# A change to a kernel

A Trainium2 kernel in raw Bass. Each change is traced through the code before it is run; then its result is given, and at the end why.

## The inputs

From the reference program:

~~~python
D_MODEL = 1024
BATCH = 1
SEQ = 256
DEPTH = 2
HEAD_DIM = 64
SWA_HEADS = 6
SWA_KV_HEADS = 2
SWA_WINDOW = 128
SWA_BLOCK = 128
SSD_HEADS = 6
SSD_HEAD_DIM = 64
SSD_D_INNER = SSD_HEADS * SSD_HEAD_DIM
SSD_GROUPS = 2
SSD_STATE = 64
SSD_CONV = 5
SSD_CHUNK = 128
DIFF_HEADS = 4
DIFF_QK_DIM = 32
DIFF_V_DIM = 2 * DIFF_QK_DIM
DIFF_Q_BLOCK = 128
N_ALIBI_HEADS = SWA_HEADS + DIFF_HEADS
A_Q_DIM = SWA_HEADS * HEAD_DIM
A_KV_DIM = SWA_KV_HEADS * HEAD_DIM
SSD_BC_DIM = SSD_GROUPS * SSD_STATE
SSD_CONV_DIM = SSD_D_INNER + 2 * SSD_BC_DIM
SSD_DT_DIM = 2 * SSD_HEADS
DIFF_QK_WIDTH = DIFF_HEADS * 2 * DIFF_QK_DIM
DIFF_V_WIDTH = DIFF_HEADS * DIFF_V_DIM
D_IN = A_Q_DIM + 2 * A_KV_DIM + SSD_D_INNER + SSD_CONV_DIM + SSD_DT_DIM + 2 * DIFF_QK_WIDTH + DIFF_V_WIDTH
D_MIX = A_Q_DIM + SSD_D_INNER + DIFF_V_WIDTH
N_EXPERT_GROUPS = 4
EXPERTS_PER_GROUP = 8
N_EXPERTS = N_EXPERT_GROUPS * EXPERTS_PER_GROUP
EXPERT_TOP_K = 2
D_FF_EXPERT = 512
NORM_EPS = 1e-6
~~~

The reference program's inputs, by name, type and shape:

~~~text
x: float32 [1, 256, 1024]
attn_norm_w: float32 [2, 1024]
w_in: float32 [2, 1024, 2444]
swa_sink: float32 [2, 6]
ssd_conv_w: float32 [2, 5, 640]
ssd_conv_b: float32 [2, 640]
ssd_dt_bias: float32 [2, 2, 6]
ssd_a_log: float32 [2, 2, 6]
ssd_d: float32 [2, 6]
ssd_norm_w: float32 [2, 384]
diff_lambda: float32 [2, 4, 32]
diff_subln_w: float32 [2, 64]
w_out: float32 [2, 1024, 1024]
ffn_norm_w: float32 [2, 1024]
w_router_group: float32 [2, 1024, 4]
b_router_group: float32 [2, 4]
w_router_expert: float32 [2, 1024, 32]
b_router_expert: float32 [2, 32]
w_gate: float32 [2, 32, 1024, 512]
w_up: float32 [2, 32, 1024, 512]
w_down: float32 [2, 32, 512, 1024]
final_norm_w: float32 [1024]
~~~

## The kernel

This version passes the check below. Parts that the changes do not touch are left out, as marked.

~~~python
import math
from contextlib import ExitStack
import concourse.bass as bass
from concourse import mybir
ALU = mybir.AluOpType
ACT = mybir.ActivationFunctionType
AX_X = mybir.AxisListType.X
F32 = mybir.dt.float32
BF16 = mybir.dt.bfloat16
I32 = mybir.dt.int32
P = 128
DEPTH, SEQ, D = 2, 256, 1024
TT = SEQ // P
KC = D // P
EPS = 1e-6
NEG = -1e30
A_H, A_KV, A_D = 6, 2, 64
REP = A_H // A_KV
WINDOW = 128
S_H, S_P, S_N, S_G, TAPS = 6, 64, 64, 2, 5
S_IN = S_H * S_P
S_REP = S_H // S_G
C_H, C_QK, C_V = 4, 32, 64
A_Q, A_K = A_H * A_D, A_KV * A_D
S_CONV = S_IN + 2 * S_G * S_N
CC = S_CONV // P
O_AQ = 0
O_AK = O_AQ + A_Q
O_AV = O_AK + A_K
O_Z = O_AV + A_K
O_XBC = O_Z + S_IN
O_DT = O_XBC + S_CONV
O_CQ = O_DT + 2 * S_H
O_CK = O_CQ + 2 * C_H * C_QK
O_CV = O_CK + 2 * C_H * C_QK
D_IN = O_CV + C_H * C_V
D_MIX = A_Q + S_IN + C_H * C_V
MC = D_MIX // P
SLOPE = [2.0 ** (-8.0 * (i + 1) / (A_H + C_H)) for i in range(A_H + C_H)]
A_SCALE, C_SCALE = A_D ** -0.5, C_QK ** -0.5
W_IN_PIECES = [(O_XBC, 512), (O_XBC + 512, O_CK - O_XBC - 512), (O_AQ, O_AV), (O_AV, O_XBC - O_AV), (O_CK, D_IN - O_CK)]
W_OUT_PIECES = [(0, 512), (512, 512)]
PIECES = len(W_IN_PIECES) + len(W_OUT_PIECES)
PW = 512
NG, EPG = 4, 8
NE = NG * EPG
FF = 512
FC = FF // P
SLOTS = 32
NQ = P // SLOTS
GQ, DQ = FF // NQ, D // NQ
EXTRA = 16
PAIRS = NE // 2
K_AN, K_FN, K_CW, K_CB = 0, KC, 2 * KC, 2 * KC + CC * TAPS
NCOL = K_CB + CC
R_SN = 0
R_SL = R_SN + S_IN
R_D = R_SL + C_V
R_DTB = R_D + S_H
R_AL = R_DTB + 2 * S_H
R_SK = R_AL + 2 * S_H
R_LP = R_SK + A_H
R_LI = R_LP + 4 * C_QK
R_RB = R_LI + 2
NROW = R_RB + NG + NE
# ... lines 66 to 86 left out
STEPS = mixer_steps()
ON_PE = {"xT", "xbc", "dt", "cq", "aq", "ak", "cum", "xs", "cb", "row", "sc", "y", "vz", "pT", "ck", "cv", "oa", "od",
         "yT", "cT", "out", "acc", "fT", "lg", "rank", "ov1", "ov2"}
ON_DVE = {"sq", "xn", "par", "lam", "dt", "dta", "conv", "silu", "cum", "xdt", "row", "sc", "nm", "y", "zs", "ybn", "ycn", "out", "sq2",
          "lg", "route", "rank", "ov1", "ov2"}
ON_ACT = {"sq", "xn", "par", "lam", "dta", "silu", "row", "sc", "vz", "zs", "pT", "ck", "cv", "oa", "od", "yT", "cT", "cq",
          "aq", "ak", "xs", "cb", "sq2", "xn2", "route"}
def shared(step):
    return step[0] in ("xT", "xbc", "fT")
def on(engine, step):
    if engine == "pe":
        return step[0] in ON_PE
    if shared(step):
        return (step[1] % 2 == 0) == (engine == "act")
    return step[0] in (ON_DVE if engine == "dve" else ON_ACT)
COUNT = {e: {} for e in ("pe", "act", "dve")}
# ... lines 103 to 106 left out
LAST_USE = [("xbc", 3), ("cq", 1), ("ak",), ("vz", 1), ("cv",)]
BANKS = 8
PE_STEPS = list(COUNT["pe"])
BANK = {}
# ... lines 111 to 117 left out
def reader(step):
    if shared(step):
        return "act" if step[1] % 2 == 0 else "dve"
    return "dve" if step[0] in ("dt", "cum", "sc", "y", "out", "lg", "rank", "ov1", "ov2") else "act"
def build_encoder(nc, x_in, cols, rows, w_in, w_out, w_router, w_gate, w_up, w_down, final_w, out):
    with ExitStack() as ctx:
        def sem(name):
            return ctx.enter_context(nc.semaphore(name))
        base = [-(-nc.sbuf_base // 64) * 64]
        def sb(name, shape, dt=F32, at=None):
            size = math.prod(shape[1:]) * (2 if dt == BF16 else 4)
            here = at[0] if at is not None else base[0]
            t = nc.alloc_sbuf_tensor_at(name, shape, dt, offset=here)
            (at if at is not None else base)[0] = here + -(-size // 64) * 64
            return t
        x = sb("x", [P, TT, D])
        ring = [sb(f"ring{i}", [P, KC * FF]) for i in range(6)]
# ... lines 135 to 138 left out
        ident = sb("ident", [P, P])
# ... lines 140 to 142 left out
        before = sb("before", [P, P])
# ... lines 144 to 147 left out
        iota = sb("iota", [P, SEQ])
# ... lines 149 to 165 left out
        PAD = SEQ + TAPS - 1
# ... lines 167 to 171 left out
        E = [sb(f"E{i}", [P, 3, P], at=q) for i in range(2)]
# ... lines 173 to 191 left out
        m2 = [arena]
        xh = sb("xh", [P, TT, D], at=m2)
        hT2 = sb("hT2", [P, KC, SEQ], at=m2)
        st2 = sb("st2", [P, 8], at=m2)
        fnw = sb("fnw", [P, KC], at=m2)
# ... lines 197 to 200 left out
        ta = sb("ta", [P, TT, NE], at=m2)
        oh = sb("oh", [P, 2, TT, NE], at=m2)
        sel = sb("sel", [P, TT, NE], at=m2)
        R = sb("R", [P, TT, NE + 1], at=m2)
        W = sb("W", [P, TT, NE + 1], at=m2)
        cnt = sb("cnt", [NE, 12 + EXTRA], at=m2)
        ovd = sb("ovd", [EXTRA, 2, NE], at=m2)
        ovv = sb("ovv", [EXTRA, 2], at=m2)
        Pb = [sb(f"Pb{i}", [P, TT, SLOTS], at=m2) for i in range(2)]
        Pw = [sb(f"Pw{i}", [P, TT, NQ, SLOTS], at=m2) for i in range(2)]
        PwT = [sb(f"PwT{i}", [P, TT, P], at=m2) for i in range(2)]
        xg = [sb(f"xg{i}", [P, KC, SLOTS], at=m2) for i in range(2)]
        eg = sb("eg", [P, GQ], at=m2)
        sg = sb("sg", [P, GQ], at=m2)
        gu = sb("gu", [P, GQ], at=m2)
        actv = sb("actv", [P, GQ], at=m2)
        actT = sb("actT", [P, P], at=m2)
        ysb = sb("ysb", [P, DQ], at=m2)
        m3 = [m2[0]]
        fw = sb("fw", [P, D], at=m3)
        fin = sb("fin", [P, TT, D], at=m3)
        assert max(m[0], m2[0], m3[0]) <= nc.sbuf_usable_end, (m[0], m2[0], m3[0], nc.sbuf_usable_end)
        ps = [ctx.enter_context(nc.psum_tensor(f"ps{i}", [P, 512], F32)) for i in range(BANKS)]
        b_prep, b_gate, b_up, b_y = ps[4], ps[5], ps[6], ps[7]
# ... lines 225 to 227 left out
        slot_ready = [sem(f"slot_ready{i}") for i in range(6)]
        waits_passed = sem("waits_passed")
        names = ("prep_ready", "prep_mm", "prep_copied", "gate_mm", "up_mm", "exp_ready", "act_ready", "actT_mm",
                 "actT_copied", "down_mm", "y_copied", "combined")
        M = {n: sem(n) for n in names}
        V = {n: sem("extra_" + n) for n in names}
        extra_loaded = [sem(f"extra_loaded{i}") for i in range(3)]
        sums_read_dve, sums_read_act = sem("sums_read_dve"), sem("sums_read_act")
        final_act, final_dve, fw_loaded, stored = sem("final_act"), sem("final_dve"), sem("fw_loaded"), sem("stored")
        NCONST = 25
        from_one = [*done.values(), *M.values(), *V.values(), sums_read_dve, sums_read_act]
        def nth(li, who, step):
            return 1 + li * len(COUNT[who]) + COUNT[who][step]
        def piece_slot(n):
            return n % 2, (PIECES + 1 - n % 2) // 2
        def extras(eng):
            n = eng.value_load(items[0:1, 2 * EXTRA:2 * EXTRA + 1], min_val=0, max_val=EXTRA)
            before_n = eng.value_load(items[0:1, 2 * EXTRA + 1:2 * EXTRA + 2], min_val=0, max_val=DEPTH * EXTRA)
            return n, before_n
        def extra_item(eng, j):
            e = eng.value_load(items[0:1, bass.ds(j, 1)], min_val=0, max_val=NE - 1)
            r = eng.value_load(items[0:1, bass.ds(j + EXTRA, 1)], min_val=0, max_val=SEQ - SLOTS)
            return e, r
        block = ctx.enter_context(nc.Block())
        @block.sync
        def _(sp_):
# ... lines 254 to 258 left out
            def load_matrix(i, ge, at, signal):
                if i < 2:
                    src = (gate_v, up_v)[i][bass.ds(ge, 1), :, :].rearrange("o p n -> p (o n)")
                    sp_.dma_start(at[:, :], src).then_inc(signal, 16)
                else:
                    src = down_v[bass.ds(ge, 1), :, :, :].rearrange("o p c d -> p (o c) d")
                    sp_.dma_start(at[:, :].rearrange("p (c d) -> p c d", c=FC), src).then_inc(signal, 16)
            freed = (M["gate_mm"], M["up_mm"], M["down_mm"])
            def load_first(li, u, i):
                sp_.wait_ge(freed[i], 1 + li * NE)
                load_matrix(i, li * NE + u, ring[3 * u + i], slot_ready[3 * u + i])
            with sp_.Fori(0, DEPTH) as li:
                def load_piece(n):
                    if n >= 2:
                        sp_.wait_ge(done["pe"], nth(li, "pe", LAST_USE[n - 2]))
                        sp_.sem_inc(waits_passed, 1)
                    src, (c0, w) = ((w_in, W_IN_PIECES[n]) if n < len(W_IN_PIECES)
                                    else (w_out, W_OUT_PIECES[n - len(W_IN_PIECES)]))
                    s, _ = piece_slot(n)
                    v = src[bass.ds(li, 1), :, c0:c0 + w].rearrange("o (k p) n -> p (o k) n", p=P)
                    sp_.dma_start(wm[s][:, :, 0:w], v).then_inc(piece_ready[s], 16)
# ... lines 280 to 283 left out
                load_piece(0)
                sp_.dma_start(colp[:, :], cols[bass.ds(li, 1), :, :].rearrange("o p n -> p (o n)")).then_inc(params_ready, 16)
                sp_.dma_start(rowp[:, :], rows[bass.ds(li, 1), :].rearrange("o n -> (o n)").partition_broadcast(P)
                              ).then_inc(params_ready, 16)
# ... lines 288 to 291 left out
                    load_first(li, (n - 2) // 3, (n - 2) % 3)
                    load_piece(n)
                load_first(li, 1, 2)
                with sp_.Fori(1, PAIRS) as p:
                    for u in range(2):
                        for i in range(3):
                            sp_.wait_ge(freed[i], 1 + li * NE + p * 2 + u - 1)
                            load_matrix(i, li * NE + p * 2 + u, ring[3 * u + i], slot_ready[3 * u + i])
                sp_.wait_ge(done["dve"], nth(li, "dve", ("ov2",)))
                sp_.sem_inc(waits_passed, 1)
                n, prev = extras(sp_)
                with sp_.If(n > 0):
                    sp_.wait_ge(M["combined"], 1 + (li + 1) * NE)
                    sp_.sem_inc(waits_passed, 1)
                    with sp_.Fori(0, n) as j:
                        sp_.wait_ge(V["combined"], 1 + prev + j)
                        sp_.sem_inc(waits_passed, 1)
                        e, _ = extra_item(sp_, j)
                        for i in range(3):
                            load_matrix(i, li * NE + e, ring[i], extra_loaded[i])
                    sp_.wait_ge(V["combined"], 1 + prev + n)
                    sp_.sem_inc(waits_passed, 1)
            sp_.wait_ge(sums_read_dve, 1 + DEPTH)
# ... lines 315 to 322 left out
        def _(pool):
            g = nc.gpsimd
            n = [0]
            def put(ins):
                n[0] += 1
                ins.then_inc(consts_ready, 1)
            def sync():
                pool.wait_ge(consts_ready, n[0])
            for signal in from_one:
                pool.sem_inc(signal, 1)
            put(g.memset(ident[:, :], 0.0))
            for t in (upto, since, before, ones):
                put(g.memset(t[:, :], 1.0))
            put(g.memset(smask[:, :, :], 0.0))
            put(g.memset(prior[:, :], 0.0))
            put(g.iota(dist[:, :], pattern=[[-1, TT * P + P]], base=P, channel_multiplier=1,
                       allow_small_or_imprecise_dtypes=True))
            put(g.iota(iota[:, :], pattern=[[1, SEQ]], base=0, channel_multiplier=0,
                       allow_small_or_imprecise_dtypes=True))
            put(g.iota(tie[:, :], pattern=[[-1, NE]], base=64, channel_multiplier=0,
                       allow_small_or_imprecise_dtypes=True))
            put(g.iota(jcol[:, 0:1], pattern=[[0, 1]], base=0, channel_multiplier=1,
                       allow_small_or_imprecise_dtypes=True))
            put(g.iota(jcol[:, 1:2], pattern=[[0, 1]], base=SLOTS, channel_multiplier=SLOTS,
                       allow_small_or_imprecise_dtypes=True))
            sync()
            row = [[1, P]]
            back = [[-1, P]]
            put(g.affine_select(out=ident[:, :], in_=ident[:, :], compare_op=ALU.not_equal, fill=1.0, base=0,
                                pattern=back, channel_multiplier=1))
            put(g.affine_select(out=upto[:, :], in_=upto[:, :], compare_op=ALU.is_ge, fill=0.0, base=0,
                                pattern=row, channel_multiplier=-1))
            put(g.affine_select(out=since[:, :], in_=since[:, :], compare_op=ALU.is_ge, fill=0.0, base=0,
                                pattern=back, channel_multiplier=1))
            put(g.affine_select(out=before[:, :], in_=before[:, :], compare_op=ALU.is_ge, fill=0.0, base=-1,
                                pattern=row, channel_multiplier=-1))
            put(g.affine_select(out=smask[:, 0, :], in_=smask[:, 0, :], compare_op=ALU.is_ge, fill=NEG, base=0,
                                pattern=row, channel_multiplier=-1))
            put(g.affine_select(out=smask[:, 1, :], in_=smask[:, 1, :], compare_op=ALU.is_ge, fill=NEG, base=0,
                                pattern=back, channel_multiplier=1))
            put(g.tensor_scalar(distw[:, :], dist[:, :], -1.0, None, ALU.mult))
            sync()
            put(g.tensor_copy(identb[:, :], ident[:, :]))
            wide, ediw = [[-1, TT * P + P]], [[1, TT * P + P]]
            put(g.affine_select(out=distw[:, :], in_=distw[:, :], compare_op=ALU.is_ge, fill=0.0, base=P,
                                pattern=wide, channel_multiplier=1))
            put(g.affine_select(out=dist[:, :], in_=dist[:, :], compare_op=ALU.is_ge, fill=0.0, base=-P,
                                pattern=ediw, channel_multiplier=-1))
            sync()
            put(g.tensor_tensor(dist[:, :], dist[:, :], distw[:, :], ALU.add))
            sync()
            put(g.affine_select(out=distw[:, :], in_=dist[:, :], compare_op=ALU.is_ge, fill=NEG, base=P + WINDOW,
                                pattern=wide, channel_multiplier=1))
            sync()
            put(g.affine_select(out=distw[:, :], in_=distw[:, :], compare_op=ALU.is_ge, fill=NEG, base=WINDOW - P,
                                pattern=ediw, channel_multiplier=-1))
            assert n[0] == NCONST
        @block.tensor
        def _(pe):
            mm, tr = nc.tensor.matmul, nc.tensor.transpose
            pe.wait_ge(consts_ready, NCONST)
            def prep(S, b, n):
                pe.wait_ge(S["prep_ready"], 1 + n)
                for t in range(TT):
                    tr(b_prep[:, SEQ + t * P:SEQ + (t + 1) * P], Pw[b][:, t, :, :].rearrange("p a b -> p (a b)"), ident[:, :])
                for k in range(KC):
                    for t in range(TT):
                        last = mm(b_prep[:, k * SLOTS:(k + 1) * SLOTS], xh[:, t, k * P:(k + 1) * P], Pb[b][:, t, :],
                                  start=(t == 0), stop=(t == TT - 1))
                last.then_inc(S["prep_mm"], 1)
            def hidden(S, b, bank, w, name):
                wv = w[:, :].rearrange("p (k f) -> p k f", k=KC)
                for k in range(KC):
                    for j in range(NQ):
                        last = mm(bank[j * SLOTS:(j + 1) * SLOTS, 0:GQ], xg[b][:, k, :], wv[:, k, j * GQ:(j + 1) * GQ],
                                  start=(k == 0), stop=(k == KC - 1))
                last.then_inc(S[name], 1)
            def act_transpose(S, n):
                pe.wait_ge(S["act_ready"], 1 + n)
                tr(b_up[:, P:2 * P], actv[:, :], ident[:, :]).then_inc(S["actT_mm"], 1)
            def down(S, w):
                wv = w[:, :].rearrange("p (c d) -> p c d", c=FC)
                for c in range(FC):
                    for j in range(NQ):
                        last = mm(b_y[j * SLOTS:(j + 1) * SLOTS, 0:DQ], actT[:, c * SLOTS:(c + 1) * SLOTS],
                                  wv[:, c, j * DQ:(j + 1) * DQ], start=(c == 0), stop=(c == FC - 1))
                last.then_inc(S["down_mm"], 1)
            def combine(S, b, n):
                pe.wait_ge(S["y_copied"], 1 + n)
                for t in range(TT):
                    for j in range(NQ):
                        last = mm(ps[j][:, t * DQ:(t + 1) * DQ], PwT[b][j * SLOTS:(j + 1) * SLOTS, t, :],
                                  ysb[j * SLOTS:(j + 1) * SLOTS, :], start=False, stop=False, skip_group_check=True)
                last.then_inc(S["combined"], 1)
            with pe.Fori(0, DEPTH) as li:
                def piece(n):
                    s, uses = piece_slot(n)
                    pe.wait_ge(piece_ready[s], (li * uses + n // 2 + 1) * 16)
                    return wm[s]
                for s in STEPS:
# ... lines 423 to 568 left out
                            last = mm(bank[:, :], mixT[:, c, t * P:(t + 1) * P], w[:, c, :], start=(c == 0), stop=(c == MC - 1))
                    elif kind == "acc":
                        pe.wait_ge(done["dve"], nth(li, "dve", ("out", TT - 1, 1)))
                        for j in range(NQ):
                            last = mm(ps[j][:, :], ident[:, :], x[:, :, j * DQ:(j + 1) * DQ], start=True, stop=True)
                    elif kind == "fT":
                        if s[1] == 0:
                            pe.wait_ge(done["act"], nth(li, "act", ("xn2",)))
# ... lines 577 to 596 left out
                    elif kind == "ov1":
                        pe.wait_ge(done["dve"], nth(li, "dve", ("rank",)))
                        pe.sem_inc(waits_passed, 1)
                        mm(bank[0:EXTRA, 0:NE], cnt[:, 12:], upto[0:NE, 0:NE], start=True, stop=True)
# ... lines 601 to 605 left out
                            mm(bank[0:1, i * EXTRA:(i + 1) * EXTRA], ovv[:, i:i + 1], ident[0:EXTRA, 0:EXTRA], start=True, stop=True)
                        last = mm(bank[0:1, 2 * EXTRA:2 * EXTRA + 1], cnt[:, 12:13], ones[0:NE, 0:1], start=True, stop=True)
                    last.then_inc(done["pe"], 1)
                prep(M, 0, li * (NE + 1) + 1)
                with pe.Fori(0, PAIRS) as p:
                    for u in range(2):
                        e = li * NE + p * 2 + u + 1
                        turn = (li * PAIRS + p + 1) * 16
                        pe.wait_ge(M["prep_copied"], 1 + li * (NE + 1) + p * 2 + u + 1)
                        pe.wait_ge(slot_ready[3 * u], turn)
                        hidden(M, u, b_gate, ring[3 * u], "gate_mm")
                        pe.wait_ge(slot_ready[3 * u + 1], turn)
                        hidden(M, u, b_up, ring[3 * u + 1], "up_mm")
                        prep(M, 1 - u, li * (NE + 1) + p * 2 + u + 2)
                        act_transpose(M, e)
                        pe.wait_ge(slot_ready[3 * u + 2], turn)
                        pe.wait_ge(M["actT_copied"], 1 + e)
                        down(M, ring[3 * u + 2])
                        combine(M, u, e)
                pe.wait_ge(done["dve"], nth(li, "dve", ("ov2",)))
                pe.sem_inc(waits_passed, 1)
                n, prev = extras(pe)
                with pe.If(n > 0):
                    pe.wait_ge(M["prep_copied"], 1 + (li + 1) * (NE + 1))
                    pe.sem_inc(waits_passed, 1)
                    with pe.Fori(0, n) as j:
                        e = prev + j + 1
                        prep(V, 0, e)
                        pe.wait_ge(V["prep_copied"], 1 + e)
                        pe.wait_ge(extra_loaded[0], e * 16)
                        hidden(V, 0, b_gate, ring[0], "gate_mm")
                        pe.wait_ge(extra_loaded[1], e * 16)
                        hidden(V, 0, b_up, ring[1], "up_mm")
                        act_transpose(V, e)
                        pe.wait_ge(extra_loaded[2], e * 16)
                        pe.wait_ge(V["actT_copied"], 1 + e)
                        down(V, ring[2])
                        combine(V, 0, e)
        @block.scalar
        def _(act):
            A = nc.scalar.activation
            act.wait_ge(x_loaded, 16)
            act.wait_ge(consts_ready, NCONST)
            def act_exp(S, n):
                act.wait_ge(S["gate_mm"], 1 + n)
                A(eg[:, :], b_gate[:, 0:GQ], ACT.Exp, scale=-1.0).then_inc(S["exp_ready"], 1)
            def actT_copy(S, n):
                act.wait_ge(S["actT_mm"], 1 + n)
                A(actT[:, :], b_up[:, P:2 * P], ACT.Copy).then_inc(S["actT_copied"], 1)
            with act.Fori(0, DEPTH) as li:
                act.wait_ge(sums_read_dve, 1 + li)
                act.sem_inc(waits_passed, 1)
                for s in STEPS:
# ... lines 659 to 715 left out
                    elif kind == "zs":
                        act.wait_ge(done["dve"], nth(li, "dve", ("silu", 4))) if s[1] == 0 else act.wait_ge(done["dve"], nth(li, "dve", ("zs", 0)))
                        last = A(tmp[:, :], vz[:, s[1], A_K:], ACT.Exp, scale=-1.0)
                    elif kind == "row":
# ... lines 720 to 765 left out
                        A(ga[:, 3, :, :], ga[:, 0, :, :], ACT.Exp)
                        last = A(gs[:, 5, :], gs[:, 4, :], ACT.Exp)
                    last.then_inc(done["act"], 1)
                with act.Fori(0, PAIRS) as p:
                    for u in range(2):
                        e = li * NE + p * 2 + u + 1
                        act_exp(M, e)
                        actT_copy(M, e)
                act.wait_ge(done["dve"], nth(li, "dve", ("ov2",)))
                act.sem_inc(waits_passed, 1)
                n, prev = extras(act)
                with act.If(n > 0):
                    with act.Fori(0, n) as j:
                        e = prev + j + 1
                        act_exp(V, e)
                        actT_copy(V, e)
                act.wait_ge(M["combined"], 1 + (li + 1) * NE)
                act.wait_ge(V["combined"], 1 + prev + n)
                for j in range(2, NQ):
                    last = A(x[:, :, j * DQ:(j + 1) * DQ], ps[j][:, :].rearrange("p (t d) -> p t d", t=TT), ACT.Copy)
                last.then_inc(sums_read_act, 1)
            act.drain()
            act.wait_ge(sums_read_dve, 1 + DEPTH)
            A(xh[:, 1, :], x[:, 1, :], ACT.Square, accum_out=st2[:, 1:2]).then_inc(final_act, 1)
        @block.vector
        def _(dve):
# ... lines 792 to 807 left out
                    dve.drain()
                    last = v.scalar_tensor_tensor(y, b, 1.5, y, ALU.add, ALU.mult)
                return last
            def prep(S, b, e, r0):
                for t in range(TT):
                    rank = R[:, t, bass.ds(e, 1)]
                    v.tensor_scalar(Pb[b][:, t, :], iota[:, bass.ds(r0, SLOTS)], rank, None, ALU.is_equal)
                    last = v.tensor_scalar(Pw[b][:, t, :, :], iota[:, bass.ds(r0, SLOTS)].unsqueeze(1).broadcast_to([P, NQ, SLOTS]),
                                           rank, W[:, t, bass.ds(e, 1)], ALU.is_equal, ALU.mult)
                last.then_inc(S["prep_ready"], 1)
            def activate(S, n):
                dve.drain()
                dve.wait_ge(S["exp_ready"], 1 + n)
                v.tensor_scalar(sg[:, :], eg[:, :], 1.0, None, ALU.add)
                dve.drain()
                v.reciprocal(eg[:, :], sg[:, :])
                dve.drain()
                v.tensor_tensor(gu[:, :], eg[:, :], b_gate[:, 0:GQ], ALU.mult)
                dve.drain()
                dve.wait_ge(S["up_mm"], 1 + n)
                v.tensor_tensor(actv[:, :], gu[:, :], b_up[:, 0:GQ], ALU.mult).then_inc(S["act_ready"], 1)
            def prep_copy(S, b, n):
                dve.wait_ge(S["prep_mm"], 1 + n)
                v.tensor_copy(PwT[b][:, :, :].rearrange("p t c -> p (t c)"), b_prep[:, SEQ:2 * SEQ])
                v.tensor_tensor(xg[b][:, :, :], b_prep[:, 0:KC * SLOTS].rearrange("p (k c) -> p k c", k=KC),
                                fnw[:, :].unsqueeze(2).broadcast_to([P, KC, SLOTS]), ALU.mult).then_inc(S["prep_copied"], 1)
            def y_copy(S, n):
                dve.wait_ge(S["down_mm"], 1 + n)
                v.tensor_copy(ysb[:, :], b_y[:, 0:DQ]).then_inc(S["y_copied"], 1)
            with dve.Fori(0, DEPTH) as li:
                dve.wait_ge(sums_read_act, 1 + li)
                dve.sem_inc(waits_passed, 1)
                for s in STEPS:
# ... lines 841 to 882 left out
                    elif kind == "conv":
                        c = s[1]
                        dve.wait_ge(done["act" if c % 2 == 0 else "dve"], nth(li, "act" if c % 2 == 0 else "dve", ("xbc", c)))
                        k = K_CW + c * TAPS
                        v.tensor_scalar(xc[:, c, :], xpad[:, c, 0:SEQ], colp[:, k:k + 1],
# ... lines 888 to 1052 left out
                    elif kind == "lg":
# ... lines 1054 to 1058 left out
                        L, Eq = lgt[:, :, 0:NG], lgt[:, :, NG:]
                        def first_of(one_hot, vals, top, score, key, k):
                            dve.drain()
                            v.tensor_tensor(score, vals, top.unsqueeze(2).broadcast_to([P, TT, k]), ALU.is_equal)
                            dve.drain()
                            v.tensor_tensor(score, score, tie[:, 0:k].unsqueeze(1).broadcast_to([P, TT, k]), ALU.mult)
                            dve.drain()
                            v.reduce_max(key, score, AX_X)
                            dve.drain()
                            return v.tensor_tensor(one_hot, score, key.unsqueeze(2).broadcast_to([P, TT, k]), ALU.is_equal)
# ... lines 1069 to 1132 left out
                            last = v.tensor_tensor(prior[:, 0:1], prior[:, 0:1], bank[0:1, 2 * EXTRA:2 * EXTRA + 1], ALU.add)
                    last.then_inc(done["dve"], 1)
                dve.drain()
                prep(M, 0, 0, 0)
                prep_copy(M, 0, li * (NE + 1) + 1)
                with dve.Fori(0, PAIRS) as p:
                    for u in range(2):
                        e = li * NE + p * 2 + u + 1
                        prep(M, 1 - u, p * 2 + u + 1, 0)
                        activate(M, e)
                        prep_copy(M, 1 - u, li * (NE + 1) + p * 2 + u + 2)
                        y_copy(M, e)
                dve.drain()
                n, prev = extras(dve)
                with dve.If(n > 0):
                    with dve.Fori(0, n) as j:
                        e = prev + j + 1
                        ex, r0 = extra_item(dve, j)
                        prep(V, 0, ex, r0)
                        prep_copy(V, 0, e)
                        activate(V, e)
                        y_copy(V, e)
                dve.wait_ge(M["combined"], 1 + (li + 1) * NE)
                dve.wait_ge(V["combined"], 1 + prev + n)
                for j in range(2):
                    last = v.tensor_copy(x[:, :, j * DQ:(j + 1) * DQ], ps[j][:, :].rearrange("p (t d) -> p t d", t=TT))
                last.then_inc(sums_read_dve, 1)
            dve.wait_ge(sums_read_act, 1 + DEPTH)
            dve.drain()
# ... lines 1162 to 1169 left out
def kernel(**inputs):
# ... lines 1171 to 1191 left out
    for name, v in given.items():
        v = np.ascontiguousarray(v)
        arrays[f"in_{name}"] = v
        args.append(nc.dram_tensor(f"in_{name}", v.shape, mybir.dt.from_np(v.dtype), kind="ExternalInput").ap())
    args.append(nc.dram_tensor("out", (1, SEQ, D), F32, kind="ExternalOutput").ap())
# ... lines 1197 to 1199 left out
~~~

## The check

Each version is built for the chip and then run in the instruction-level simulator with its race detector on. The run must end, and the outputs must be finite and agree with the reference within bounds. A version can fail by a data race, a semaphore race, a deadlock, NaN or inf, wrong values, a read of memory that it has not written, or a refusal by the build. The simulator fills memory that was never written with NaN and refuses most reads of bytes that still belong to an earlier tile.

## Change 1, to the kernel above

~~~diff
--- before.py
+++ after.py
@@ -50,7 +50,9 @@
 NQ = P // SLOTS
 GQ, DQ = FF // NQ, D // NQ
 EXTRA = 16
-PAIRS = NE // 2
+HALF = KC // 2
+BATCHES = NE // NQ
+TURNS = BATCHES // 2
 K_AN, K_FN, K_CW, K_CB = 0, KC, 2 * KC, 2 * KC + CC * TAPS
 NCOL = K_CB + CC
 R_SN = 0
@@ -201,21 +203,21 @@
         ta = sb("ta", [P, TT, NE], at=m2)
         oh = sb("oh", [P, 2, TT, NE], at=m2)
         sel = sb("sel", [P, TT, NE], at=m2)
-        R = sb("R", [P, TT, NE + 1], at=m2)
-        W = sb("W", [P, TT, NE + 1], at=m2)
+        R = sb("R", [P, TT, NE + NQ], at=m2)
+        W = sb("W", [P, TT, NE + NQ], at=m2)
         cnt = sb("cnt", [NE, 12 + EXTRA], at=m2)
         ovd = sb("ovd", [EXTRA, 2, NE], at=m2)
         ovv = sb("ovv", [EXTRA, 2], at=m2)
-        Pb = [sb(f"Pb{i}", [P, TT, SLOTS], at=m2) for i in range(2)]
-        Pw = [sb(f"Pw{i}", [P, TT, NQ, SLOTS], at=m2) for i in range(2)]
+        Pb = sb("Pb", [P, TT, P], at=m2)
+        Pw = sb("Pw", [P, TT, P], at=m2)
         PwT = [sb(f"PwT{i}", [P, TT, P], at=m2) for i in range(2)]
-        xg = [sb(f"xg{i}", [P, KC, SLOTS], at=m2) for i in range(2)]
+        xg = [sb(f"xg{i}", [P, KC, P], at=m2) for i in range(2)]
         eg = sb("eg", [P, GQ], at=m2)
         sg = sb("sg", [P, GQ], at=m2)
         gu = sb("gu", [P, GQ], at=m2)
         actv = sb("actv", [P, GQ], at=m2)
         actT = sb("actT", [P, P], at=m2)
-        ysb = sb("ysb", [P, DQ], at=m2)
+        ysb = sb("ysb", [P, D], at=m2)
         m3 = [m2[0]]
         fw = sb("fw", [P, D], at=m3)
         fin = sb("fin", [P, TT, D], at=m3)
@@ -228,7 +230,7 @@
         slot_ready = [sem(f"slot_ready{i}") for i in range(6)]
         waits_passed = sem("waits_passed")
         names = ("prep_ready", "prep_mm", "prep_copied", "gate_mm", "up_mm", "exp_ready", "act_ready", "actT_mm",
-                 "actT_copied", "down_mm", "y_copied", "combined")
+                 "actT_copied", "down_mm", "y_copied_act", "y_copied_dve", "combined")
         M = {n: sem(n) for n in names}
         V = {n: sem("extra_" + n) for n in names}
         extra_loaded = [sem(f"extra_loaded{i}") for i in range(3)]
@@ -292,7 +294,7 @@
                     load_first(li, (n - 2) // 3, (n - 2) % 3)
                     load_piece(n)
                 load_first(li, 1, 2)
-                with sp_.Fori(1, PAIRS) as p:
+                with sp_.Fori(1, NE // 2) as p:
                     for u in range(2):
                         for i in range(3):
                             sp_.wait_ge(freed[i], 1 + li * NE + p * 2 + u - 1)
@@ -301,7 +303,7 @@
                 sp_.sem_inc(waits_passed, 1)
                 n, prev = extras(sp_)
                 with sp_.If(n > 0):
-                    sp_.wait_ge(M["combined"], 1 + (li + 1) * NE)
+                    sp_.wait_ge(M["combined"], 1 + (li + 1) * BATCHES)
                     sp_.sem_inc(waits_passed, 1)
                     with sp_.Fori(0, n) as j:
                         sp_.wait_ge(V["combined"], 1 + prev + j)
@@ -381,38 +383,43 @@
         def _(pe):
             mm, tr = nc.tensor.matmul, nc.tensor.transpose
             pe.wait_ge(consts_ready, NCONST)
-            def prep(S, b, n):
-                pe.wait_ge(S["prep_ready"], 1 + n)
-                for t in range(TT):
-                    tr(b_prep[:, SEQ + t * P:SEQ + (t + 1) * P], Pw[b][:, t, :, :].rearrange("p a b -> p (a b)"), ident[:, :])
-                for k in range(KC):
+            def prep(S, b, n, half, w):
+                if half == 0:
+                    pe.wait_ge(S["prep_ready"], 1 + n)
                     for t in range(TT):
-                        last = mm(b_prep[:, k * SLOTS:(k + 1) * SLOTS], xh[:, t, k * P:(k + 1) * P], Pb[b][:, t, :],
+                        tr(b_y[0:w, SEQ + t * P:SEQ + (t + 1) * P], Pw[:, t, 0:w], ident[:, :])
+                else:
+                    pe.wait_ge(S["prep_copied"], 2 * n)
+                for k in range(HALF):
+                    for t in range(TT):
+                        c = half * HALF + k
+                        last = mm(b_prep[:, k * w:(k + 1) * w], xh[:, t, c * P:(c + 1) * P], Pb[:, t, 0:w],
                                   start=(t == 0), stop=(t == TT - 1))
                 last.then_inc(S["prep_mm"], 1)
-            def hidden(S, b, bank, w, name):
+            def hidden(S, b, u, bank, w, name):
                 wv = w[:, :].rearrange("p (k f) -> p k f", k=KC)
                 for k in range(KC):
                     for j in range(NQ):
-                        last = mm(bank[j * SLOTS:(j + 1) * SLOTS, 0:GQ], xg[b][:, k, :], wv[:, k, j * GQ:(j + 1) * GQ],
+                        last = mm(bank[j * SLOTS:(j + 1) * SLOTS, 0:GQ], xg[b][:, k, u * SLOTS:(u + 1) * SLOTS], wv[:, k, j * GQ:(j + 1) * GQ],
                                   start=(k == 0), stop=(k == KC - 1))
                 last.then_inc(S[name], 1)
             def act_transpose(S, n):
                 pe.wait_ge(S["act_ready"], 1 + n)
                 tr(b_up[:, P:2 * P], actv[:, :], ident[:, :]).then_inc(S["actT_mm"], 1)
-            def down(S, w):
+            def down(S, w, n):
+                pe.wait_ge(S["y_copied_act"], n)
+                pe.wait_ge(S["y_copied_dve"], n)
                 wv = w[:, :].rearrange("p (c d) -> p c d", c=FC)
                 for c in range(FC):
                     for j in range(NQ):
                         last = mm(b_y[j * SLOTS:(j + 1) * SLOTS, 0:DQ], actT[:, c * SLOTS:(c + 1) * SLOTS],
                                   wv[:, c, j * DQ:(j + 1) * DQ], start=(c == 0), stop=(c == FC - 1))
                 last.then_inc(S["down_mm"], 1)
-            def combine(S, b, n):
-                pe.wait_ge(S["y_copied"], 1 + n)
+            def combine(S, b, n, w):
                 for t in range(TT):
-                    for j in range(NQ):
-                        last = mm(ps[j][:, t * DQ:(t + 1) * DQ], PwT[b][j * SLOTS:(j + 1) * SLOTS, t, :],
-                                  ysb[j * SLOTS:(j + 1) * SLOTS, :], start=False, stop=False, skip_group_check=True)
+                    for h in range(2):
+                        last = mm(ps[2 * t + h][:, :], PwT[b][0:w, t, :], ysb[0:w, h * PW:(h + 1) * PW],
+                                  start=False, stop=False, skip_group_check=True)
                 last.then_inc(S["combined"], 1)
             with pe.Fori(0, DEPTH) as li:
                 def piece(n):
@@ -569,8 +576,9 @@
                             last = mm(bank[:, :], mixT[:, c, t * P:(t + 1) * P], w[:, c, :], start=(c == 0), stop=(c == MC - 1))
                     elif kind == "acc":
                         pe.wait_ge(done["dve"], nth(li, "dve", ("out", TT - 1, 1)))
-                        for j in range(NQ):
-                            last = mm(ps[j][:, :], ident[:, :], x[:, :, j * DQ:(j + 1) * DQ], start=True, stop=True)
+                        for t in range(TT):
+                            for h in range(2):
+                                last = mm(ps[2 * t + h][:, :], ident[:, :], x[:, t, h * PW:(h + 1) * PW], start=True, stop=True)
                     elif kind == "fT":
                         if s[1] == 0:
                             pe.wait_ge(done["act"], nth(li, "act", ("xn2",)))
@@ -606,41 +614,54 @@
                             mm(bank[0:1, i * EXTRA:(i + 1) * EXTRA], ovv[:, i:i + 1], ident[0:EXTRA, 0:EXTRA], start=True, stop=True)
                         last = mm(bank[0:1, 2 * EXTRA:2 * EXTRA + 1], cnt[:, 12:13], ones[0:NE, 0:1], start=True, stop=True)
                     last.then_inc(done["pe"], 1)
-                prep(M, 0, li * (NE + 1) + 1)
-                with pe.Fori(0, PAIRS) as p:
-                    for u in range(2):
-                        e = li * NE + p * 2 + u + 1
-                        turn = (li * PAIRS + p + 1) * 16
-                        pe.wait_ge(M["prep_copied"], 1 + li * (NE + 1) + p * 2 + u + 1)
-                        pe.wait_ge(slot_ready[3 * u], turn)
-                        hidden(M, u, b_gate, ring[3 * u], "gate_mm")
-                        pe.wait_ge(slot_ready[3 * u + 1], turn)
-                        hidden(M, u, b_up, ring[3 * u + 1], "up_mm")
-                        prep(M, 1 - u, li * (NE + 1) + p * 2 + u + 2)
-                        act_transpose(M, e)
-                        pe.wait_ge(slot_ready[3 * u + 2], turn)
-                        pe.wait_ge(M["actT_copied"], 1 + e)
-                        down(M, ring[3 * u + 2])
-                        combine(M, u, e)
+                g0 = li * (BATCHES + 1) + 1
+                prep(M, 0, g0, 0, P)
+                prep(M, 0, g0, 1, P)
+                with pe.Fori(0, TURNS) as turn:
+                    for b in range(2):
+                        g = g0 + turn * 2 + b
+                        pe.wait_ge(M["prep_copied"], 1 + 2 * g)
+                        for u in range(NQ):
+                            r = 3 * (u % 2)
+                            e = li * NE + (turn * 2 + b) * NQ + u + 1
+                            used = li * (NE // 2) + turn * NQ + (b * NQ + u) // 2 + 1
+                            pe.wait_ge(slot_ready[r], used * 16)
+                            hidden(M, b, u, b_gate, ring[r], "gate_mm")
+                            pe.wait_ge(slot_ready[r + 1], used * 16)
+                            hidden(M, b, u, b_up, ring[r + 1], "up_mm")
+                            if u == 1:
+                                prep(M, 1 - b, g + 1, 0, P)
+                            elif u == 2:
+                                prep(M, 1 - b, g + 1, 1, P)
+                            act_transpose(M, e)
+                            pe.wait_ge(slot_ready[r + 2], used * 16)
+                            pe.wait_ge(M["actT_copied"], 1 + e)
+                            down(M, ring[r + 2], e)
+                        pe.wait_ge(M["y_copied_act"], 1 + e)
+                        pe.wait_ge(M["y_copied_dve"], 1 + e)
+                        combine(M, b, li * BATCHES + turn * 2 + b, P)
                 pe.wait_ge(done["dve"], nth(li, "dve", ("ov2",)))
                 pe.sem_inc(waits_passed, 1)
                 n, prev = extras(pe)
                 with pe.If(n > 0):
-                    pe.wait_ge(M["prep_copied"], 1 + (li + 1) * (NE + 1))
+                    pe.wait_ge(M["prep_copied"], 1 + 2 * (li + 1) * (BATCHES + 1))
                     pe.sem_inc(waits_passed, 1)
                     with pe.Fori(0, n) as j:
                         e = prev + j + 1
-                        prep(V, 0, e)
-                        pe.wait_ge(V["prep_copied"], 1 + e)
+                        prep(V, 0, e, 0, SLOTS)
+                        prep(V, 0, e, 1, SLOTS)
+                        pe.wait_ge(V["prep_copied"], 1 + 2 * e)
                         pe.wait_ge(extra_loaded[0], e * 16)
-                        hidden(V, 0, b_gate, ring[0], "gate_mm")
+                        hidden(V, 0, 0, b_gate, ring[0], "gate_mm")
                         pe.wait_ge(extra_loaded[1], e * 16)
-                        hidden(V, 0, b_up, ring[1], "up_mm")
+                        hidden(V, 0, 0, b_up, ring[1], "up_mm")
                         act_transpose(V, e)
                         pe.wait_ge(extra_loaded[2], e * 16)
                         pe.wait_ge(V["actT_copied"], 1 + e)
-                        down(V, ring[2])
-                        combine(V, 0, e)
+                        down(V, ring[2], e)
+                        pe.wait_ge(V["y_copied_act"], 1 + e)
+                        pe.wait_ge(V["y_copied_dve"], 1 + e)
+                        combine(V, 0, e, SLOTS)
         @block.scalar
         def _(act):
             A = nc.scalar.activation
@@ -652,6 +673,11 @@
             def actT_copy(S, n):
                 act.wait_ge(S["actT_mm"], 1 + n)
                 A(actT[:, :], b_up[:, P:2 * P], ACT.Copy).then_inc(S["actT_copied"], 1)
+            def y_copy(S, u, n):
+                act.wait_ge(S["down_mm"], 1 + n)
+                for j in range(NQ // 2):
+                    last = A(ysb[u * SLOTS:(u + 1) * SLOTS, j * DQ:(j + 1) * DQ], b_y[j * SLOTS:(j + 1) * SLOTS, 0:DQ], ACT.Copy)
+                last.then_inc(S["y_copied_act"], 1)
             with act.Fori(0, DEPTH) as li:
                 act.wait_ge(sums_read_dve, 1 + li)
                 act.sem_inc(waits_passed, 1)
@@ -766,11 +792,12 @@
                         A(ga[:, 3, :, :], ga[:, 0, :, :], ACT.Exp)
                         last = A(gs[:, 5, :], gs[:, 4, :], ACT.Exp)
                     last.then_inc(done["act"], 1)
-                with act.Fori(0, PAIRS) as p:
-                    for u in range(2):
-                        e = li * NE + p * 2 + u + 1
+                with act.Fori(0, BATCHES) as g:
+                    for u in range(NQ):
+                        e = li * NE + g * NQ + u + 1
                         act_exp(M, e)
                         actT_copy(M, e)
+                        y_copy(M, u, e)
                 act.wait_ge(done["dve"], nth(li, "dve", ("ov2",)))
                 act.sem_inc(waits_passed, 1)
                 n, prev = extras(act)
@@ -779,10 +806,11 @@
                         e = prev + j + 1
                         act_exp(V, e)
                         actT_copy(V, e)
-                act.wait_ge(M["combined"], 1 + (li + 1) * NE)
+                        y_copy(V, 0, e)
+                act.wait_ge(M["combined"], 1 + (li + 1) * BATCHES)
                 act.wait_ge(V["combined"], 1 + prev + n)
-                for j in range(2, NQ):
-                    last = A(x[:, :, j * DQ:(j + 1) * DQ], ps[j][:, :].rearrange("p (t d) -> p t d", t=TT), ACT.Copy)
+                for h in range(2):
+                    last = A(x[:, 1, h * PW:(h + 1) * PW], ps[2 + h][:, :], ACT.Copy)
                 last.then_inc(sums_read_act, 1)
             act.drain()
             act.wait_ge(sums_read_dve, 1 + DEPTH)
@@ -808,13 +836,21 @@
                     dve.drain()
                     last = v.scalar_tensor_tensor(y, b, 1.5, y, ALU.add, ALU.mult)
                 return last
-            def prep(S, b, e, r0):
+            def prep(g):
+                four = [P, TT, NQ, SLOTS]
+                one_hot, weighted = (p[:, :, :].rearrange("p t (e s) -> p t e s", e=NQ) for p in (Pb, Pw))
+                v.tensor_tensor(one_hot, iota[:, 0:SLOTS].unsqueeze(1).unsqueeze(1).broadcast_to(four),
+                                R[:, :, bass.ds(g * NQ, NQ)].unsqueeze(3).broadcast_to(four), ALU.is_equal)
+                dve.drain()
+                v.tensor_tensor(weighted, one_hot, W[:, :, bass.ds(g * NQ, NQ)].unsqueeze(3).broadcast_to(four), ALU.mult
+                                ).then_inc(M["prep_ready"], 1)
+            def prep_extra(e, r0):
                 for t in range(TT):
                     rank = R[:, t, bass.ds(e, 1)]
-                    v.tensor_scalar(Pb[b][:, t, :], iota[:, bass.ds(r0, SLOTS)], rank, None, ALU.is_equal)
-                    last = v.tensor_scalar(Pw[b][:, t, :, :], iota[:, bass.ds(r0, SLOTS)].unsqueeze(1).broadcast_to([P, NQ, SLOTS]),
-                                           rank, W[:, t, bass.ds(e, 1)], ALU.is_equal, ALU.mult)
-                last.then_inc(S["prep_ready"], 1)
+                    v.tensor_scalar(Pb[:, t, 0:SLOTS], iota[:, bass.ds(r0, SLOTS)], rank, None, ALU.is_equal)
+                    last = v.tensor_scalar(Pw[:, t, 0:SLOTS], iota[:, bass.ds(r0, SLOTS)], rank, W[:, t, bass.ds(e, 1)],
+                                           ALU.is_equal, ALU.mult)
+                last.then_inc(V["prep_ready"], 1)
             def activate(S, n):
                 dve.drain()
                 dve.wait_ge(S["exp_ready"], 1 + n)
@@ -826,14 +862,18 @@
                 dve.drain()
                 dve.wait_ge(S["up_mm"], 1 + n)
                 v.tensor_tensor(actv[:, :], gu[:, :], b_up[:, 0:GQ], ALU.mult).then_inc(S["act_ready"], 1)
-            def prep_copy(S, b, n):
-                dve.wait_ge(S["prep_mm"], 1 + n)
-                v.tensor_copy(PwT[b][:, :, :].rearrange("p t c -> p (t c)"), b_prep[:, SEQ:2 * SEQ])
-                v.tensor_tensor(xg[b][:, :, :], b_prep[:, 0:KC * SLOTS].rearrange("p (k c) -> p k c", k=KC),
-                                fnw[:, :].unsqueeze(2).broadcast_to([P, KC, SLOTS]), ALU.mult).then_inc(S["prep_copied"], 1)
-            def y_copy(S, n):
+            def prep_copy(S, b, n, half, w):
+                dve.wait_ge(S["prep_mm"], 2 * n + half)
+                if half == 0:
+                    v.tensor_copy(PwT[b][0:w, :, :].rearrange("p t c -> p (t c)"), b_y[0:w, SEQ:2 * SEQ])
+                ks = slice(half * HALF, (half + 1) * HALF)
+                v.tensor_tensor(xg[b][:, ks, 0:w], b_prep[:, 0:HALF * w].rearrange("p (k c) -> p k c", k=HALF),
+                                fnw[:, ks].unsqueeze(2).broadcast_to([P, HALF, w]), ALU.mult).then_inc(S["prep_copied"], 1)
+            def y_copy(S, u, n):
                 dve.wait_ge(S["down_mm"], 1 + n)
-                v.tensor_copy(ysb[:, :], b_y[:, 0:DQ]).then_inc(S["y_copied"], 1)
+                for j in range(NQ // 2, NQ):
+                    last = v.tensor_copy(ysb[u * SLOTS:(u + 1) * SLOTS, j * DQ:(j + 1) * DQ], b_y[j * SLOTS:(j + 1) * SLOTS, 0:DQ])
+                last.then_inc(S["y_copied_dve"], 1)
             with dve.Fori(0, DEPTH) as li:
                 dve.wait_ge(sums_read_act, 1 + li)
                 dve.sem_inc(waits_passed, 1)
@@ -1133,29 +1173,35 @@
                             last = v.tensor_tensor(prior[:, 0:1], prior[:, 0:1], bank[0:1, 2 * EXTRA:2 * EXTRA + 1], ALU.add)
                     last.then_inc(done["dve"], 1)
                 dve.drain()
-                prep(M, 0, 0, 0)
-                prep_copy(M, 0, li * (NE + 1) + 1)
-                with dve.Fori(0, PAIRS) as p:
-                    for u in range(2):
-                        e = li * NE + p * 2 + u + 1
-                        prep(M, 1 - u, p * 2 + u + 1, 0)
-                        activate(M, e)
-                        prep_copy(M, 1 - u, li * (NE + 1) + p * 2 + u + 2)
-                        y_copy(M, e)
+                g0 = li * (BATCHES + 1) + 1
+                prep(0)
+                prep_copy(M, 0, g0, 0, P)
+                prep_copy(M, 0, g0, 1, P)
+                with dve.Fori(0, TURNS) as turn:
+                    for b in range(2):
+                        for u in range(NQ):
+                            e = li * NE + (turn * 2 + b) * NQ + u + 1
+                            if u == 0:
+                                prep(turn * 2 + b + 1)
+                            activate(M, e)
+                            if u == 1 or u == 2:
+                                prep_copy(M, 1 - b, g0 + turn * 2 + b + 1, u - 1, P)
+                            y_copy(M, u, e)
                 dve.drain()
                 n, prev = extras(dve)
                 with dve.If(n > 0):
                     with dve.Fori(0, n) as j:
                         e = prev + j + 1
                         ex, r0 = extra_item(dve, j)
-                        prep(V, 0, ex, r0)
-                        prep_copy(V, 0, e)
+                        prep_extra(ex, r0)
+                        prep_copy(V, 0, e, 0, SLOTS)
+                        prep_copy(V, 0, e, 1, SLOTS)
                         activate(V, e)
-                        y_copy(V, e)
-                dve.wait_ge(M["combined"], 1 + (li + 1) * NE)
+                        y_copy(V, 0, e)
+                dve.wait_ge(M["combined"], 1 + (li + 1) * BATCHES)
                 dve.wait_ge(V["combined"], 1 + prev + n)
-                for j in range(2):
-                    last = v.tensor_copy(x[:, :, j * DQ:(j + 1) * DQ], ps[j][:, :].rearrange("p (t d) -> p t d", t=TT))
+                for h in range(2):
+                    last = v.tensor_copy(x[:, 0, h * PW:(h + 1) * PW], ps[h][:, :])
                 last.then_inc(sums_read_dve, 1)
             dve.wait_ge(sums_read_act, 1 + DEPTH)
             dve.drain()
~~~

### Trace

1. The hunks in order.
- Constants: `PAIRS` goes; `HALF` = 4, `BATCHES` = 8, `TURNS` = 4.
- SBUF: `R`, `W` widen from 33 to 36 columns; `Pb`, `Pw` become single [128, 2, 128] tensors; `xg[i]` [128, 8, 128]; `ysb` [128, 1024].
- Semaphores: `y_copied` splits into `y_copied_act`, `y_copied_dve`.
- Sync: loop bound `NE // 2` = 16 as before; `combined` target uses `BATCHES`.
- PE helpers: `prep` in two halves, its transposes move from `b_prep` (ps[4]) to `b_y` (ps[7]) columns 256:512; `hidden` slices `xg`; `down` waits on both `y_copied_*`; `combine` writes `ps[2*t+h]`.
- PE `acc`: seeds `ps[2*t+h]`.
- PE expert loop: 4 turns × 2 batches × 4 experts; extras with w = 32.
- ACT: new `y_copy` reads `b_y` partitions 0:64; reads back ps[2], ps[3].
- DVE: batched `prep`, `prep_extra`, halved `prep_copy` reading `b_y[0:w, 256:512]`, `y_copy` reading `b_y` partitions 64:128; reads back ps[0], ps[1].

2. Space. In arena `m2`, per partition: `xg` grows 2 × 3072, `ysb` 3072, `Pb` 512, `Pw` shrinks 1024, `R` and `W` stay at 320 padded bytes: +8704 bytes. The arena's start and the mixer's allocations are left out, so the total cannot be formed.

3. Counts, li = 0, g0 = 1, every `M` semaphore starting at 1 (`from_one`). DVE `prep(0)` makes `prep_ready` 2, and PE waits `1 + n` = 2. Half 0 makes `prep_mm` 2; DVE waits `2 * n + half` = 2. `prep_copied` becomes 2, PE half 1 waits `2 * n` = 2, `prep_mm` becomes 3, DVE waits 3, `prep_copied` becomes 3 = `1 + 2 * g`. A layer has 9 preps, so `prep_copied` ends at 19 = `1 + 2 * 1 * 9`; for li = 1, g0 = 10, the waits are 11 on `prep_ready` and 20 on `prep_mm`, one past the layer-0 totals 10 and 19. `used`: turn 0, b 0 gives 1, 1, 2, 2; b 1 gives 3, 3, 4, 4; turn 3, b 1, u 3 gives 16, the number of loads per slot. `combined` ends layer 0 at 9 = `1 + BATCHES`. All agree.

4. Can the queues block each other? At u = 1 (e = 2) PE runs prep half 0, then waits for `act_ready` 3; DVE runs `activate(2)`, `prep_copy` half 0, `y_copy(2)`. At u = 2 PE waits for `prep_copied` 4, which needs only `prep_mm` 4, issued at u = 1. `down(e)` waits for the copies of e − 1, which need only `down_mm` of e − 1. No cycle forms.

5. The transposes into `b_y` at u = 1. PE order is `down(M, ring[2], 1)`, two `hidden` calls, then `prep(M, 1, 2, 0, P)`, whose only wait is `pe.wait_ge(S["prep_ready"], 1 + n)` = 3, followed by `tr(b_y[0:w, SEQ + t * P:...])` on all four quadrants. Meanwhile ACT's `y_copy(M, 0, 1)` reads `b_y[0:64, 0:256]` and DVE's reads `b_y[64:128, 0:256]`, both released by `down_mm` ≥ 2. Does anything put those reads before the transposes? `prep_ready` 3 comes from DVE's `prep(1)` at u = 0, which precedes `activate(1)` and `y_copy(M, 0, 1)` on that queue. The other PE waits in between are `slot_ready[3]` and `slot_ready[4]`; at `used` = 1 these come from `load_first`, gated by `freed[i]` ≥ 1, and in later trips by PE's own semaphores. The waits on `y_copied_*` ≥ 2 sit in `down(M, ring[5], 2)`, after the transposes. The columns are disjoint, but the Trainium skill's page "PSUM — Partial Sum Buffer" states that two engines on one bank × quadrant collide even at different addresses, and that guards must go by bank × quadrant. A PE write and two reads of ps[7] are therefore unordered, first at li = 0, turn 0, b 0, u = 1.

6. The matching read. DVE's `v.tensor_copy(PwT[b][0:w...], b_y[0:w, SEQ:2 * SEQ])` at u = 1 waits for `prep_mm` ≥ 4 and follows `activate(2)`. PE's `down(M, ring[5], 2)` writes `b_y[:, 0:256]` after `actT_copied` ≥ 3 and `y_copied_*` ≥ 2. Those trace back to `act_ready` 3 and `y_copy(1)`, both earlier on the DVE queue than this copy; `prep_copied` ≥ 4 is waited for only at u = 2. ACT's `y_copy(M, 1, 2)`, released by `down_mm` ≥ 3, is likewise not ordered after it on quadrants 0 and 1. These are two further unguarded pairs in ps[7], in the same trip.

7. The two `y_copy` functions together. ACT takes j = 0, 1 (quadrants 0, 1), DVE j = 2, 3 (quadrants 2, 3); the same page reports different quadrants of one bank as clean. They write disjoint column ranges of `ysb`.

8. `ysb` against `combine`. The next batch's first `y_copy` waits for a `down_mm` issued after `combine`'s matmuls; the page above states that matmuls start and complete in program order, which closes it. `combine` itself follows waits for `1 + e` on both copy semaphores, by which all four row groups are written.

9. Single `Pb`, `Pw`. `prep(1)` at turn 0, u = 0 overwrites what PE read in prep g = 1; DVE has passed `prep_mm` ≥ 3. That increment rides on the last matmul of half 1, behind the transposes, which the page "TensorE: Matmul & The Clock Gate" describes as matmuls in a transpose mode. Later trips pass the half-1 wait at u = 2 of the batch before. `b_prep` half 1 is held by `prep_copied` ≥ 2n. `xg[1-b]` and `PwT[1-b]` are rewritten after a `prep_mm` that comes later than their last PE readers.

10. Widened `R`, `W`. The last `prep(turn * 2 + b + 1)` has g = 8 and reads columns 32:36, in bounds. The writers of `R` and `W` are left out and unchanged by the diff; whether columns 33:36 get written cannot be told. Such a read comes at turn 3, b 1, far later than step 5.

11. Layout and legality. `acc`, `combine` and both read-backs use `ps[2*t+h]` for `x[:, t, h*512:(h+1)*512]`, one bank each. `b_prep[:, k*128:(k+1)*128]` for k < 4 fills 512 columns, each group finished before the next `start`. `down`'s four groups occupy separate quadrants and no transpose falls inside them. `prep_copy`'s multiply has one PSUM input. The new DVE `prep` has a `drain` between writing and reading `one_hot`, and its inputs start at partition 0.

12. Weighing. Steps 5 and 6 find missing order on bank ps[7] in the printed lines, on every schedule, from the second expert of layer 0. The possible unwritten read of step 10 comes later and rests on unseen lines; the space total is open. The forecast is a PSUM bank conflict on `b_y`, reported as a data race.

Verdict before the run: it fails with a data race (chance of passing: 17 in 100).

### Result

The version failed with a data race.

~~~text
PsumBankConflict: PSUM bank conflict (core 0): PE WRITE(ps7) and the earlier Activation READ(ps7) both use PSUM bank 7, partitions 0-31, and nothing orders them: the earlier instruction is Activation instruction #137 and engine PE is only synchronized with Activation instructions through #136.
Prior Instruction I-3006 : ACT Activation wait:S[down_mm]>=R[Activation_tmp_2999] out=[dt.float32@ysb_137_set:[[1024, 32], [1, 256]]] in=[dt.float32@ps7_set:[[512, 32], [1, 256]], 0, 1, 0] func=ActivationFunctionType.Copy 
Current Instruction I-1581 :  PE Matmult wait:S[prep_ready]>=R[PE_tmp_1578] out=[dt.float32@ps7_set+256:[[512, 128], [1, 128]]] in=[dt.float32@ident_61_set:[[128, 128], [1, 128]], dt.float32@Pw_127_set:[[256, 128], [1, 128]]] start_tensor_calc=True stop_tensor_calc=True is_transpose=True tile_size=(128, 128) tile_position=(0, 0) 
~~~

## Trying a fix

Step 5: the PE write at `ps7_set+256`, waiting only on `prep_ready`, is the t = 0 transpose; Activation #137 (I-3006) is `y_copy`'s j = 0 read at u = 0. The `y_copied_*` waits must precede the transposes; step 6's pairs need `prep_copied` before `down`. Extras already wait.

~~~diff
--- before.py
+++ after.py
@@ -631,4 +631,6 @@
                             hidden(M, b, u, b_up, ring[r + 1], "up_mm")
                             if u == 1:
+                                pe.wait_ge(M["y_copied_act"], e)
+                                pe.wait_ge(M["y_copied_dve"], e)
                                 prep(M, 1 - b, g + 1, 0, P)
                             elif u == 2:
@@ -637,4 +639,6 @@
                             pe.wait_ge(slot_ready[r + 2], used * 16)
                             pe.wait_ge(M["actT_copied"], 1 + e)
+                            if u == 1:
+                                pe.wait_ge(M["prep_copied"], 2 * (g + 1))
                             down(M, ring[r + 2], e)
                         pe.wait_ge(M["y_copied_act"], 1 + e)
~~~

The transposes now follow both copies of expert e − 1, and `down` follows the `PwT` copy, so ACT's next read does too. DVE runs `activate` and the half-0 copy before `y_copy`, and that copy needs only `prep_mm`, so no cycle forms. The counts reuse those of `down` and half 1. The chief risk is a hidden second fault: columns 33:36 of `R` and `W`, whose writers are left out. Chance of passing: 77 in 100.

The patched version passed the check.

The run confirms that the waits close the conflict and no deadlock forms; the patched version was not run on a chip. It cures the fault: transposes, both copies and `down` are now ordered on ps7. It orders more than ps7 needs at u = 1: half 0's `b_prep` matmuls also wait for `y_copied_*`, and `down` also waits for the `xg` multiply. The second hunk, for step 6's pairs, was not tested alone. The printed extras need no mending.

## Why change 1 failed

The Trainium skill's page "PSUM — Partial Sum Buffer" gives the rule: two engines on one bank × quadrant need an order, even at disjoint columns. Before the change the transposes and their read-out used `b_prep`, a bank apart from `b_y`, and `combine` waited on `y_copied` right after every `down`. The change moved that wait to the start of the next `down`, which at u = 1 comes after the transposes. By that page an overlap on a chip raises `PSUM_COLLISION`, status 1004, with wrong reads (not run).

The trace in hindsight. Step 5 decided it: it listed PE's waits between `down(M, ring[2], 1)` and the transposes, found none on `y_copied_act`, and applied the bank × quadrant rule. The pairs of step 6 are real in the code, but no run shows them by themselves; the patched version orders them with its wait on `prep_copied`. Steps 2 and 10 rested on left-out lines. The failing version was built and reached the simulator, so the +8704 bytes fit. The patched version keeps the read of columns 32:36 of `R` and `W` and passes, so that read raises no fault in the simulator.

To carry over. When a change moves data into spare columns of a PSUM bank already in use, list every access to that bank × quadrant. Check that semaphores, directly or through a chain, order the new write and its read-out against each access by another engine, reads against reads included; disjoint columns give no protection.
